# A change to a kernel

A Trainium2 kernel in Tile for eight cores. Each change is traced through the code before it is run; then its result is given, and at the end why.

## The inputs

From the reference program:

~~~python
D_MODEL = 1024
BATCH = 1
SEQ = 1024
DEPTH = 1
DEC_BATCH = 1
DEC_SEQ = 256
PAST_LEN = 128
F32 = jnp.float32
N_MIXERS = 4
EXPAND = 2
E_WIDTH = EXPAND * D_MODEL
NORM_EPS = 1e-6
CHUNK = 64
HG_DK = 128
HG_HEADS = E_WIDTH // HG_DK
HG_DV = E_WIDTH // HG_HEADS
HY_EMB = 33
HY_BANDS = (HY_EMB - 1) // 2
HY_FH = 64
HY_INNER = 2
HY_SHORT = 3
HY_FAST_DECAY = 0.3
HY_SLOW_DECAY = 1.5
HY_TARGET = 1e-2
HY_FILTER_SCALE = 0.05
RT_HEADS = 4
RT_QK = D_MODEL
RT_DK = RT_QK // RT_HEADS
RT_DV = E_WIDTH // RT_HEADS
RT_ROPE_BASE = 10000.0
LRU_CONV = 4
LRU_BLOCKS = 16
LRU_BS = E_WIDTH // LRU_BLOCKS
LRU_C = 8.0
N_HG = len(range(0, DEPTH, N_MIXERS))
N_HY = len(range(1, DEPTH, N_MIXERS))
N_RT = len(range(2, DEPTH, N_MIXERS))
N_LRU = len(range(3, DEPTH, N_MIXERS))
kernel_name = 'hybrid_bidir_interleaved_encoder'
~~~

The reference program's inputs, by name, type and shape, before any split over the cores:

~~~text
x_prompt: bfloat16 [1, 1024, 1024]
x_sample: bfloat16 [1, 256, 1024]
c_prompt: bfloat16 [1, 1024]
c_sample: bfloat16 [1, 1024]
ada_w: bfloat16 [1, 1024, 3072]
ada_b: bfloat16 [1, 3072]
norm_g: bfloat16 [1, 1024]
final_g: bfloat16 [1024]
hg_lb: bfloat16 [2, 2048]
hg_w_in: bfloat16 [1, 1024, 10240]
hg_norm_g: bfloat16 [1, 128]
hg_w_out: bfloat16 [1, 2048, 1024]
hy_w_in: bfloat16 [0, 1024, 8192]
hy_b_in: bfloat16 [0, 8192]
hy_conv_w: bfloat16 [0, 3, 6144]
hy_conv_b: bfloat16 [0, 6144]
hy_f_w1: bfloat16 [0, 33, 64]
hy_f_b1: bfloat16 [0, 64]
hy_f_w2: bfloat16 [0, 2, 64, 64]
hy_f_b2: bfloat16 [0, 2, 64]
hy_f_wout: bfloat16 [0, 64, 4096]
hy_f_freq: bfloat16 [0, 64]
hy_skip: bfloat16 [0, 2048]
hy_w_out: bfloat16 [0, 2048, 1024]
rt_w_in: bfloat16 [0, 1024, 6144]
rt_gn_g: bfloat16 [0, 2048]
rt_w_out: bfloat16 [0, 2048, 1024]
lru_w_in: bfloat16 [0, 1024, 4096]
lru_conv_w: bfloat16 [0, 4, 2048]
lru_conv_b: bfloat16 [0, 2048]
lru_gate_w: bfloat16 [0, 2, 2, 16, 128, 128]
lru_gate_b: bfloat16 [0, 2, 2, 2048]
lru_lambda: bfloat16 [0, 2, 2048]
lru_w_out: bfloat16 [0, 2048, 1024]
~~~

## The kernel

This version passes the check below. Parts that the changes do not touch are left out, as marked.

~~~python
from contextlib import ExitStack
import numpy as np
import ml_dtypes
import concourse.bass as bass
import concourse.tile as tile
from concourse import mybir
from concourse.libnrt import TRN2_NUM_CORES_PER_NODE, ArmIdentity, PhysicalAddress, get_dma_mask_from_physical
from concourse.kernels.custom_comms.mesh import tile_mesh_allgather_device, tile_mesh_alltoall_device
F32 = mybir.dt.float32
BF16 = mybir.dt.bfloat16
U16 = mybir.dt.uint16
ACT = mybir.ActivationFunctionType
ALU = mybir.AluOpType
ALL8 = ("core_a", "core_b", "hbm")
GROUPS = [list(range(8))]
D = 1024
NTOK = 1280
NBLK = 10
NCH = 20
KT = 8
QSCALE = 2.0 ** -6
ONESV = 2.0 ** 12 / 128.0
EPS = 1e-6
TGS = [(0, 256), (256, 256), (512, 512), (1024, 256)]
WGS = [(0, 512, (0, 1)), (512, 512, (2,)), (1024, 256, (3,))]
TG_OF = [0, 0, 1, 1, 2, 2, 2, 2, 3, 3]
SQ_ENG = "avavavavav"
SET_E = "natural_log_exp_and_others"
SET_S = "sigmoid_and_others"
def input_shard_spec():
    return {
        "ada_w": (None, None, ALL8),
        "ada_b": (None, ALL8),
        "hg_lb": (None, ALL8),
    }
def weave(main, side, start=0, every=1):
    side = list(side)
    for i, m in enumerate(main):
        m()
        if i >= start:
            for _ in range(every):
                if side:
                    side.pop(0)()
    for s in side:
        s()
def kernel(tc: tile.TileContext, ins: dict, outs: list) -> None:
# ... lines 47 to 59 left out
    with ExitStack() as es:
        pool = lambda name, bufs, **kw: es.enter_context(tc.tile_pool(name=name, bufs=bufs, **kw))
        cst = pool("cst", 1)
        wk = pool("wk", 2)
        wp = pool("wp", 1)
        psA = pool("psA", 3, space=bass.MemoryType.PSUM)
        psS = pool("psS", 2, space=bass.MemoryType.PSUM)
        psU = pool("psU", 2, space=bass.MemoryType.PSUM)
        psO = pool("psO", 1, space=bass.MemoryType.PSUM)
        es.enter_context(tc.manual_schedule(engines={mybir.EngineType.PE, mybir.EngineType.Activation, mybir.EngineType.DVE}))
        nc.scalar.preload_act_table_set(SET_E)
        sgp = pool("sgp", 1)
        early_es = ExitStack()
        ep = early_es.enter_context(tc.tile_pool(name="early", bufs=1))
        cT = cst.tile([128, 2, 8], BF16, name="cT")
        nc.sync.dma_start(out=cT[:, 0, :], in_=ins["c_prompt"][0, :].rearrange("(p k) -> p k", p=128))
        nc.sync.dma_start(out=cT[:, 1, :], in_=ins["c_sample"][0, :].rearrange("(p k) -> p k", p=128))
        adaw = ep.tile([128, 8, 384], BF16, name="adaw")
        nc.sync.dma_start(out=adaw[:], in_=ins["ada_w"][0].rearrange("(p k) c -> p k c", p=128))
        ident = cst.tile([128, 128], BF16, name="ident")
        nc.sync.dma_start(out=ident[:], in_=ident_d[:, :])
        vecs = cst.tile([128, 128], BF16, name="vecs")
# ... lines 82 to 86 left out
        xt = [ep.tile([128, D], BF16, name=f"x{b}") for b in range(NBLK)]
        wseg = {}
        def load_x(b0, b1):
            for b in range(b0, b1):
                src = xp[0, b * 128:(b + 1) * 128, :] if b < 8 else xs[0, (b - 8) * 128:(b - 7) * 128, :]
                nc.sync.dma_start(out=xt[b][:], in_=src)
        def load_w(sname, seg):
            w = wp.tile([128, 8, 256], BF16, name=f"w_{sname}", tag=f"w_{sname}")
            nc.sync.dma_start(
                out=w[:],
                in_=w_in[0][:, bass.ds(pid * 256 + seg * 2048, 256)].rearrange("(k p) c -> p k c", p=128),
            )
            wseg[sname] = w
# ... lines 100 to 107 left out
        mask = cst.tile([128, 2, 128], U16, name="mask")
        nc.sync.dma_start(out=mask[:], in_=mask_d[:, :, :])
        sel = cst.tile([128, 128], F32, name="sel")
        nc.sync.dma_start(out=sel[:], in_=sel_d[:, :])
        wo_v = w_out[0].rearrange("(r h p) c -> p h r c", h=2, p=128)
        wo0 = cst.tile([128, 8, D], BF16, name="wo0")
        for i in range(2):
            nc.sync.dma_start(out=wo0[:, 4 * i:4 * i + 4, :], in_=wo_v[:, 0, 4 * i:4 * i + 4, :])
        epst = cst.tile([128, 1], F32, name="epst")
        nc.vector.memset(epst[:], EPS)
        ce = cst.tile([128, 16], F32, name="ce")
# ... lines 119 to 121 left out
        cs = cst.tile([128, 2, 8], BF16, name="cs")
        nc.vector.tensor_tensor(cs[:].rearrange("p a b -> p (a b)"), ce[:], cT[:].rearrange("p a b -> p (a b)"), ALU.mult)
        aps = psS.tile([128, 8], F32, name="aps", tag="s")
# ... lines 125 to 128 left out
        vps = psS.tile([128, 128], BF16, name="vps", tag="s")
        nc.tensor.transpose(vps[:], vecs[:], ident[:])
        vv = cst.tile([128, 16], F32, name="vv")
        nc.vector.tensor_copy(vv[:], vps[:, 0:16])
        adam = cst.tile([128, 3, 2], F32, name="adam")
        nc.vector.tensor_tensor(adam[:], aps[:, 0:6].rearrange("p (a b) -> p a b", b=2),
                                vv[:, 8:11].unsqueeze(2).to_broadcast([128, 3, 2]), ALU.add)
        modr = cst.tile([128, 8, 6], F32, name="modr")
        tile_mesh_allgather_device(tc, modr[:], adam[:].rearrange("p a b -> p (a b)"), "R p f -> S p R f", replica_groups=GROUPS)
        mod = modr[:].rearrange("p r (j s) -> p (r j) s", s=2)
        amul = cst.tile([128, 8, 2], F32, name="amul")
        shf = cst.tile([128, 8, 2], F32, name="shf")
        def modulation():
            nc.vector.scalar_tensor_tensor(amul[:], mod[:, 8:16, :], 1.0, vv[:, 0:8].unsqueeze(2).to_broadcast([128, 8, 2]),
                                           ALU.add, ALU.mult)
            nc.vector.tensor_copy(shf[:], mod[:, 0:8, :])
        lbt = cst.tile([128, 4, 2], F32, name="lbt")
        lb = cst.tile([128, 2], F32, name="lb")
        oml = cst.tile([128, 2], F32, name="oml")
        noml = cst.tile([128, 2], F32, name="noml")
        ngs = cst.tile([128, 1], F32, name="ngs")
        mx, e0, e1, sm = (lbt[:, i, :] for i in range(4))
        def lower_bound_exp():
            l0, l1 = vv[:, 11:13], vv[:, 13:15]
            nc.vector.tensor_tensor(mx, l0, l1, ALU.max)
            nc.vector.tensor_tensor(e0, l0, mx, ALU.subtract)
            nc.vector.tensor_tensor(e1, l1, mx, ALU.subtract)
            nc.scalar.activation(lbt[:, 1:3, :], lbt[:, 1:3, :], ACT.Exp)
        def lower_bound():
            nc.vector.tensor_tensor(sm, e0, e1, ALU.add)
            nc.vector.reciprocal(sm, sm)
            nc.vector.tensor_tensor(lb[:], e0, sm, ALU.mult)
            nc.vector.tensor_tensor(oml[:], e1, sm, ALU.mult)
            nc.vector.tensor_scalar(noml[:], oml[:], -1.0, None, ALU.mult)
            nc.vector.tensor_scalar(ngs[:], vv[:, 15:16], 1.0 / QSCALE, None, ALU.mult)
        ps_rot = [(psA, "a"), (psS, "s"), (psU, "u"), (psO, "o")]
        rot = [0, 0, 0, 1, 1, 2, 2, 3]
        hT = [cst.tile([128, 8, n], BF16, name=f"hT{gi}") for gi, (t0, n) in enumerate(TGS)]
        dgs = {}
        ss = cst.tile([128, NBLK], F32, name="ss")
        def square(b):
            junk = ep.tile([128, D], BF16, name="junk", tag="junk", bufs=3)
            if SQ_ENG[b] == "a":
                nc.scalar.activation(junk[:], xt[b][:], ACT.Square, accum_out=ss[:, b:b + 1])
            else:
                eng = nc.vector if SQ_ENG[b] == "v" else nc.gpsimd
                eng.scalar_tensor_tensor(junk[:], xt[b][:], 1.0, xt[b][:], ALU.mult, ALU.mult, accum_out=ss[:, b:b + 1])
        mhalf = cst.tile([128, 8], F32, name="mhalf")
        nc.gpsimd.memset(mhalf[:], -0.5)
        def rstd(b0, b1, on_pool=False):
            r = ss[:, b0:b1]
            if on_pool:
                nc.gpsimd.tensor_scalar(r, r, 1.0 / D, EPS, ALU.mult, ALU.add)
                nc.gpsimd.tensor_tensor(r, r, mhalf[:, 0:b1 - b0], ALU.pow)
            else:
                nc.scalar.activation(r, r, ACT.Ln, scale=1.0 / D, bias=epst[:])
                nc.scalar.activation(r, r, ACT.Exp, scale=-0.5)
            for b in range(b0, b1):
                dg = ep.tile([128, 128], BF16, name="dg", tag="dg", bufs=10)
                nc.vector.tensor_scalar(dg[:], ident[:], ss[:, b:b + 1], None, ALU.mult)
                dgs[b] = dg
        xcnt = [0]
        def xT_group(gi, k, wide):
            t0, n = TGS[gi]
            nb = n // 128
            sq = 0 if gi < 3 else 1
            if wide:
                pp, tg = ps_rot[rot[xcnt[0] % 8]]
            else:
                pp, tg = ps_rot[(1, 1, 2, 2, 3)[xcnt[0] % 5]]
            ps = pp.tile([128, 512], F32, name="xps", tag=tg)
            xcnt[0] += 1
            for j in range(nb):
                nc.tensor.matmul(ps[:, 128 * j:128 * j + 128], lhsT=xt[t0 // 128 + j][:, 128 * k:128 * k + 128],
                                 rhs=dgs[t0 // 128 + j][:], start=True, stop=True)
            if k % 2 == 0:
                nc.scalar.activation(hT[gi][:, k, :], ps[:, 0:n], ACT.Identity, scale=amul[:, k, sq:sq + 1], bias=shf[:, k, sq:sq + 1])
            else:
                nc.vector.tensor_scalar(hT[gi][:, k, :], ps[:, 0:n], amul[:, k, sq:sq + 1], shf[:, k, sq:sq + 1], ALU.mult, ALU.add)
# ... lines 208 to 218 left out
        ones = cst.tile([128, 128], BF16, name="ones")
        nc.gpsimd.memset(ones[:], ONESV)
        rmask = cst.tile([128, 640], BF16, name="rmask")
        nc.gpsimd.memset(rmask[:], 1.0)
        nc.gpsimd.memset(rmask[:].rearrange("p (c j) -> p c j", j=32)[:, :, 0:1], 0.0)
        sgs = {(h, d): sgp.tile([128, NTOK], F32, name=f"sg{h}{d}", tag=f"sg{h}{d}") for h in range(2) for d in range(2)}
        def proj_mm(w, c0, gi):
            n = TGS[gi][1]
            ps = psA.tile([128, 512], F32, name="ps", tag="a")
            for k in range(8):
                nc.tensor.matmul(ps[:, 0:n], lhsT=w[:, k, c0:c0 + 128], rhs=hT[gi][:, k, :], start=(k == 0), stop=(k == 7))
            return ps[:, 0:n]
        def p_f(h, d, gi):
            t0, n = TGS[gi]
            ps = proj_mm(wseg["ff" if d == 0 else "fb"], 128 * h, gi)
            nc.scalar.activation(sgs[h, d][:, t0:t0 + n], ps, ACT.Sigmoid)
        def proj_wide(w, c0, wi):
            ps = psA.tile([128, 512], F32, name="ps", tag="a")
            for gi in WGS[wi][2]:
                o0, n = TGS[gi][0] - WGS[wi][0], TGS[gi][1]
                for k in range(8):
                    nc.tensor.matmul(ps[:, o0:o0 + n], lhsT=w[:, k, c0:c0 + 128], rhs=hT[gi][:, k, :], start=(k == 0), stop=(k == 7))
            return ps[:, 0:WGS[wi][1]]
        qs = {}
        def p_q(h, wi):
            t0, n, _ = WGS[wi]
            if h not in qs:
                qs[h] = sgp.tile([128, NTOK], BF16, name="qs", tag="qs")
            ps = proj_wide(wseg["q"], 128 * h, wi)
            sg = wk.tile([128, 512], F32, name="sgt", tag="sgt")
            nc.scalar.activation(sg[:, 0:n], ps, ACT.Sigmoid)
            nc.vector.scalar_tensor_tensor(qs[h][:, t0:t0 + n], ps, QSCALE, sg[:, 0:n], ALU.mult, ALU.mult)
        zr = {}
        def p_z(h, wi):
            t0, n, _ = WGS[wi]
            if h not in zr:
                zr[h] = sgp.tile([128, NTOK], F32, name=f"zr{h}", tag=f"sg0{h}")
            ps = proj_wide(wseg["z"], 128 * h, wi)
            nc.scalar.activation(zr[h][:, t0:t0 + n], ps, ACT.Copy)
        kks = {}
        def mk_kk(h, d):
            kk = sgp.tile([128, NTOK], BF16, name=f"kk{d}", tag=f"kk{d}")
            nc.scalar.activation(kk[:], sgs[h, d][:], ACT.Identity, scale=noml[:, h:h + 1], bias=oml[:, h:h + 1])
            kks[h, d] = kk
        gb = cst.tile([128, D], BF16, name="gb")
        gbs = cst.tile([128, 256], BF16, name="gbs")
        gate16 = cst.tile([128, 2, 8], BF16, name="gate16")
        gT = cst.tile([16, 128], BF16, name="gT")
        gdram = nc.dram_tensor("gate_rows", [2, 8, 128], BF16, kind="Internal")
        def gate_rows():
            nc.vector.tensor_copy(gate16[:], mod[:, 16:24, :].rearrange("p k s -> p s k"))
            gps = psS.tile([16, 128], BF16, name="gps", tag="s")
            nc.tensor.transpose(gps[:], gate16[:].rearrange("p s k -> p (s k)"), ident[:])
            nc.vector.tensor_copy(gT[:], gps[:])
            nc.sync.dma_start(out=gdram[:, :, :].rearrange("s k p -> (s k) p"), in_=gT[:])
            nc.sync.dma_start(out=gb[:], in_=gdram[0, :, :].rearrange("k p -> (k p)").partition_broadcast(128))
            for j in range(4):
                nc.sync.dma_start(out=gbs[32 * j:32 * j + 32, :],
                                  in_=gdram[1, 2 * j:2 * j + 2, :].rearrange("k p -> (k p)").partition_broadcast(32))
        nc.scalar.preload_act_table_set(SET_S)
        P = lambda fn, *a: (lambda: fn(*a))
        p_f(0, 0, 0)
        p_f(1, 0, 0)
        for k in range(8):
            xT_group(1, k, False)
        p_f(0, 1, 0)
        p_f(1, 1, 0)
        for b in range(4, 10):
            square(b)
        rstd(4, 8, True)
        rstd(8, 10, True)
        weave([P(p_f, 0, 0, 1), P(p_f, 1, 0, 1), P(p_f, 0, 1, 1), P(p_f, 1, 1, 1)],
              [P(xT_group, 2, k, False) for k in range(8)], 0, 2)
        weave([P(p_f, 0, 0, 2), P(p_f, 0, 1, 2), P(p_q, 0, 0)],
              [P(xT_group, 3, k, False) for k in range(8)], 0, 3)
        for d in range(2):
            p_f(0, d, 3)
            mk_kk(0, d)
        p_q(0, 1)
        p_q(0, 2)
        gate_rows()
        early_es.close()
        main_es = ExitStack()
        hd = main_es.enter_context(tc.tile_pool(name="hd", bufs=1, reuse_waits="tile"))
        vfull = hd.tile([128, NBLK, 256], BF16, name="vfull")
        Pb, kx, gX = [[], []], [], []
        for d in range(2):
            for h in range(2):
                p = hd.tile([128, NBLK, 128], BF16, name=f"P{h}{d}")
                nc.gpsimd.memset(p[:], 0.0)
                Pb[h].append(p)
            p = hd.tile([128, NTOK], BF16, name=f"kx{d}")
            nc.gpsimd.memset(p[:], 0.0)
            kx.append(p)
            p = hd.tile([128, NCH, 32], F32, name=f"gX{d}")
            nc.gpsimd.memset(p[:, :, 31:32] if d == 0 else p[:, :, 0:1], 0.0)
            gX.append(p)
        def p_v(b2):
            ps = psA.tile([128, 512], F32, name="ps", tag="a")
            for bb in range(2):
                b = 2 * b2 + bb
                gi = TG_OF[b]
                tl = b * 128 - TGS[gi][0]
                for k in range(8):
                    nc.tensor.matmul(ps[:, 256 * bb:256 * bb + 256], lhsT=hT[gi][:, k, tl:tl + 128], rhs=wseg["v"][:, k, :],
                                     start=(k == 0), stop=(k == 7))
            nc.scalar.activation(vfull[:, 2 * b2:2 * b2 + 2, :].rearrange("p b c -> p (b c)"), ps[:], ACT.Copy)
        fl = lambda ap: ap.rearrange("p c j -> p (c j)")
        nat = lambda t: t[:].rearrange("p (c h j) -> p h c j", h=2, j=32)
        c64 = lambda t: t[:].rearrange("p (c j) -> p c j", j=64)
        b2c = lambda t: t[:].rearrange("p (b c j) -> p b c j", c=2, j=64)
        bc64 = lambda ap: ap.unsqueeze(2).to_broadcast([128, NBLK, 64])
        def gating(h, d, res):
            sg3 = c64(sgs[h, d])
            sc, bi = oml[:, h:h + 1], lb[:, h:h + 1]
            gI = hd.tile([128, NCH, 32], F32, name="gI", tag="gI", bufs=2)
            gE = hd.tile([128, NCH], F32, name="gE", tag="gE", bufs=2)
            dd = hd.tile([128, 2, NCH, 32], F32, name="dd", tag="dd", bufs=2)
            f, l = d, 1 - d
            lr = hd.tile([128, 2, NCH], F32, name="lr", tag="lr", bufs=2)
            lq = hd.tile([128, 3, NBLK], F32, name="lq", tag="lq", bufs=2)
            x1 = hd.tile([128, NBLK, 2], BF16, name="x1", tag="x1", bufs=2)
            x2 = hd.tile([128, NBLK, 2], BF16, name="x2", tag="x2", bufs=2)
            x3 = hd.tile([128, 2, NBLK], BF16, name="x3", tag="x3", bufs=2)
            ww = hd.tile([128, NBLK], F32, name="ww", tag=f"ww{d}", bufs=2)
            two = lambda ap: ap.rearrange("p (b c) -> p b c", c=2)
            ctx = {}
            def s1():
                if d == 0:
                    nc.scalar.activation(gI[:], sg3[:, :, 32:64], ACT.Ln, scale=sc, bias=bi)
                    nc.vector.tensor_tensor_scan(fl(dd[:, 1]), rmask[:], fl(gI[:]), 0.0, ALU.mult, ALU.add)
                else:
                    nc.scalar.activation(gI[:], sg3[:, :, 0:32], ACT.Ln, scale=sc, bias=bi)
                    nc.vector.tensor_tensor_scan(fl(dd[:, 0])[:, ::-1], rmask[:], fl(gI[:])[:, ::-1], 0.0, ALU.mult, ALU.add)
            def s2():
                if d == 0:
                    nc.scalar.activation(gX[0][:, :, 0:31], sg3[:, :, 1:32], ACT.Ln, scale=sc, bias=bi)
                    nc.scalar.activation(gE[:], sg3[:, :, 0], ACT.Ln, scale=sc, bias=bi)
                    nc.vector.tensor_tensor_scan(fl(dd[:, 0])[:, ::-1], rmask[:], fl(gX[0][:])[:, ::-1], 0.0, ALU.mult, ALU.subtract)
# ... lines 358 to 366 left out
                nc.vector.tensor_tensor(lq[:, 0, :], e1b[:, :, f], wb[:, :, l], ALU.add)
                nc.vector.tensor_tensor(lq[:, 1, :], r2b[:, :, l], wb[:, :, f], ALU.add)
                nc.vector.tensor_tensor(lq[:, 2, :], wb[:, :, f], wb[:, :, l], ALU.add)
                ctx["e1"] = e1b
                ddf = dd[:].rearrange("p h c j -> p (h c j)")
                nc.vector.tensor_scalar(ddf, ddf, -86.0, 86.0, ALU.max, ALU.min)
            def s3():
                ei = hd.tile([128, NTOK], BF16, name="ei", tag="ei")
                nc.scalar.activation(nat(ei), dd[:], ACT.Exp, scale=-1.0)
                nc.scalar.activation(x1[:], ctx["e1"], ACT.Exp)
                nc.scalar.activation(x3[:], lq[:, 0:2, :], ACT.Exp)
                nc.scalar.activation(ww[:], lq[:, 2, :], ACT.Exp)
                nc.scalar.activation(x2[:], two(lr[:, 0, :]), ACT.Exp)
                kt = hd.tile([128, NTOK], BF16, name=f"kt{d}", tag=f"kt{d}")
                kb = hd.tile([128, NTOK], BF16, name=f"kb{d}", tag=f"kb{d}")
                khx = hd.tile([128, NBLK, 64], BF16, name=f"khx{d}", tag=f"khx{d}")
                nc.vector.tensor_tensor(kt[:], kks[h, d][:], ei[:], ALU.mult)
                nc.vector.tensor_tensor(b2c(kb)[:, :, f], b2c(kt)[:, :, f], bc64(x3[:, 0, :]), ALU.mult)
                nc.vector.tensor_tensor(b2c(kb)[:, :, l], b2c(kt)[:, :, l], bc64(x1[:, :, l]), ALU.mult)
                nc.gpsimd.tensor_copy(nat(kx[d])[:, d], nat(kt)[:, d])
                nc.vector.tensor_tensor(khx[:], b2c(kt)[:, :, f], bc64(x1[:, :, f]), ALU.mult)
                res.update(kt=kt, kb=kb, khx=khx, ww=ww)
            def s4():
                ee = hd.tile([128, NTOK], BF16, name="ee", tag="ee")
                nc.scalar.activation(nat(ee), dd[:], ACT.Exp)
                qt = hd.tile([128, NTOK], BF16, name=f"qt{d}", tag=f"qt{d}")
                qb = hd.tile([128, NTOK], BF16, name=f"qb{d}", tag=f"qb{d}", bufs=2)
                qhx = hd.tile([128, NBLK, 64], BF16, name=f"qhx{d}", tag=f"qhx{d}")
                nc.vector.tensor_tensor(qt[:], qs[h][:], ee[:], ALU.mult)
                nc.gpsimd.tensor_tensor(qhx[:], b2c(qt)[:, :, l], bc64(x2[:, :, l]), ALU.mult)
                nc.gpsimd.tensor_tensor(b2c(qb)[:, :, f], b2c(qt)[:, :, f], bc64(x2[:, :, f]), ALU.mult)
                nc.gpsimd.tensor_tensor(b2c(qb)[:, :, l], b2c(qt)[:, :, l], bc64(x3[:, 1, :]), ALU.mult)
                res.update(qt=qt, qb=qb, qhx=qhx)
            return [s1, s2, s3, s4]
        BG = ((0, 4), (4, 4), (8, 2))
        def att_kT(h, g):
            steps = []
            for d in range(2):
                kT = hd.tile([128, NBLK, 128], BF16, name=f"kT{d}", tag=f"kT{d}", bufs=2 - d)
                g[d]["kT"] = kT
                for b0, nb in ((8, 2), (0, 4), (4, 4)) if d == 0 else ((8, 2), (4, 4), (0, 4)):
                    def f(d=d, b0=b0, nb=nb, kT=kT):
                        tp = psS.tile([128, 512], BF16, name="tp", tag="s")
                        for j in range(nb):
                            nc.tensor.transpose(tp[:, 128 * j:128 * j + 128], g[d]["kb"][:, 128 * (b0 + j):128 * (b0 + j) + 128], ident[:])
                        nc.scalar.activation(kT[:, b0:b0 + nb, :].rearrange("p b c -> p (b c)"), tp[:, 0:128 * nb], ACT.Copy)
                    steps.append(f)
            return steps
        def att_state(h, g):
            Sp = [hd.tile([128, NBLK, 128], BF16, name=f"Sp{d}", tag=f"Sp{d}") for d in range(2)]
            for d in range(2):
                g[d]["Sp"] = Sp[d]
            steps = []
            for bls in (((8, 0, 1, 2), (9, 7, 6, 5)), ((3, 4, 5, 6), (4, 3, 2, 1))):
                def fn(bls=bls):
                    us = []
                    for d in range(2):
                        ups = psU.tile([128, 4, 128], F32, name="ups", tag="u")
                        for jj, b in enumerate(bls[d]):
                            nc.tensor.matmul(ups[:, jj], lhsT=g[d]["kT"][:, b, :], rhs=vfull[:, b, 128 * h:128 * h + 128], start=True, stop=True)
                        us.append(ups)
                    for i in range(4):
                        for d in range(2):
                            b = bls[d][i]
                            U = us[d][:, i, :]
                            if b in ((0, 8) if d == 0 else (7, 9)):
                                nc.vector.tensor_copy(Sp[d][:, b, :], U)
                            else:
                                prv = b - 1 if d == 0 else b + 1
                                nc.vector.scalar_tensor_tensor(Sp[d][:, b, :], Sp[d][:, prv, :], g[d]["ww"][:, b:b + 1], U, ALU.mult, ALU.add)
                steps.append(fn)
            return steps
        half = lambda ap, hf: ap.rearrange("p (c h j) -> p h c j", h=2, j=32)[:, hf]
        def att_scores(h, g):
            steps = []
            for d in range(2):
                for b0, nb in ((8, 2), (0, 4), (4, 4)):
                    def f(b0=b0, nb=nb, d=d):
                        f, l = d, 1 - d
                        sp = psS.tile([128, 512], F32, name="sps", tag="s")
                        for j in range(nb):
                            b = b0 + j
                            spb = sp[:, 128 * j:128 * j + 128]
                            for keys, hf in ((g[d]["kt"], 1 - d), (kx[d], d)):
                                for c in range(2):
                                    cs_ = slice(128 * b + 64 * c, 128 * b + 64 * c + 64)
                                    hs = slice(128 * b + 64 * c + 32 * hf, 128 * b + 64 * c + 32 * hf + 32)
                                    nc.tensor.matmul(spb[64 * c:64 * c + 64, 64 * c + 32 * hf:64 * c + 32 * hf + 32],
                                                     lhsT=keys[:, cs_], rhs=g[d]["qt"][:, hs], start=True, stop=True, skip_group_check=True)
                            sl_ = slice(128 * b + 64 * l, 128 * b + 64 * l + 64)
                            sf_ = slice(128 * b + 64 * f, 128 * b + 64 * f + 64)
                            cr = [(f, l, g[d]["khx"][:, b, :], g[d]["qhx"][:, b, :]),
                                  (l, f, g[d]["kb"][:, sl_], g[d]["qb"][:, sf_])]
                            for (rc_, cc_, lh, rh) in (cr if f == 0 else cr[::-1]):
                                nc.tensor.matmul(spb[64 * rc_:64 * rc_ + 64, 64 * cc_:64 * cc_ + 64], lhsT=lh, rhs=rh,
                                                 start=True, stop=True, skip_group_check=True)
                        nc.vector.copy_predicated(Pb[h][d][:, b0:b0 + nb, :], mask[:, d, :].unsqueeze(1).to_broadcast([128, nb, 128]), sp[:, 0:128 * nb].rearrange("p (b c) -> p b c", c=128))
                    steps.append(f)
            return steps
        og = [cst.tile([128, 8, 160], BF16, name=f"og{h}") for h in range(2)]
        def og_view(h, b0, nb):
            return og[h][:, b0:b0 + nb, 0:128] if b0 < 8 else og[h][:, :, 128:160]
        def att_out(h, g, zg, banks):
            steps = []
            for i, (b0, nb) in enumerate(((8, 2), (0, 4), (4, 4))):
                n = 128 * nb
                pp, tg = banks[i]
                st = {}
                def fo_(b0=b0, nb=nb, n=n, pp=pp, tg=tg, st=st):
                    ops = pp.tile([128, 512], F32, name="ops", tag=tg)
                    for j in range(nb):
                        b = b0 + j
                        mms = []
                        for d in range(2):
                            mms.append((128 * j, 128, vfull[:, b, 128 * h:128 * h + 128], Pb[h][d][:, b, :]))
                        for d in range(2):
                            if b not in ((0, 8) if d == 0 else (7, 9)):
                                prv = b - 1 if d == 0 else b + 1
                                mms.append((128 * j, 128, g[d]["Sp"][:, prv, :], g[d]["qb"][:, 128 * b:128 * b + 128]))
                        for i, (o0, w, l, r) in enumerate(mms):
                            nc.tensor.matmul(ops[:, o0:o0 + w], lhsT=l, rhs=r, start=(i == 0), stop=(i == len(mms) - 1), skip_group_check=True)
                    o2 = wk.tile([128, 512], BF16, name="o2", tag="o2")
                    nc.scalar.activation(o2[:, 0:n], ops[:, 0:n], ACT.Square)
                    st.update(ops=ops, o2=o2)
                def fn_(b0=b0, nb=nb, n=n, st=st):
                    ms = psS.tile([128, 512], F32, name="ms", tag="s")
                    nc.tensor.matmul(ms[:, 0:n], lhsT=ones[:], rhs=st["o2"][:, 0:n], start=True, stop=True)
                    lnm = wk.tile([128, 512], F32, name="lnm", tag="sgt")
                    nc.scalar.activation(lnm[:, 0:n], ms[:, 0:n], ACT.Ln, bias=epst[:])
                    rs = wk.tile([128, 512], BF16, name="rs", tag="rs")
                    nc.scalar.activation(rs[:, 0:n], lnm[:, 0:n], ACT.Exp, scale=-0.5)
                    t = 128 if b0 < 8 else 32
                    v3 = lambda ap: ap.rearrange("p (s t) -> p s t", t=t)
                    if zg is None:
                        nc.vector.tensor_tensor(og_view(h, b0, nb), v3(st["ops"][:, 0:n]), v3(rs[:, 0:n]), ALU.mult)
                    else:
                        nc.vector.tensor_tensor(og_view(h, b0, nb), v3(st["oz"][:, 0:n]), v3(rs[:, 0:n]), ALU.mult)
                def fz_(b0=b0, n=n, st=st):
                    oz = wk.tile([128, 512], BF16, name="oz", tag="oz")
                    nc.vector.tensor_tensor(oz[:, 0:n], st["ops"][:, 0:n], zg()[:, 128 * b0:128 * b0 + n], ALU.mult)
                    st.update(oz=oz)
                steps.append((fo_, fn_, fz_ if zg is not None else (lambda: None)))
            return steps
        nc.scalar.preload_act_table_set(SET_E)
        gA, gB = [{}, {}], [{}, {}]
        g0, g1 = gating(0, 0, gA[0]), gating(0, 1, gA[1])
        g0[0]()
        g0[1]()
        p_z(0, 0)
        g1[0]()
        g1[1]()
        p_z(0, 1)
        p_z(0, 2)
        g0[2]()
        p_z(1, 0)
        g0[3]()
        p_z(1, 1)
        g1[2]()
        p_z(1, 2)
        g1[3]()
        nc.scalar.preload_act_table_set(SET_S)
        zgs = {}
        def z_gate(h):
            zs = hd.tile([128, NTOK], BF16, name="zs", tag="zs")
            nc.scalar.activation(zs[:], zr[h][:], ACT.Sigmoid)
            zg = hd.tile([128, NTOK], BF16, name=f"zg{h}")
            nc.vector.scalar_tensor_tensor(zg[:], zr[h][:], ngs[:], zs[:], ALU.mult, ALU.mult)
            zgs[h] = zg
        kTA, scA = att_kT(0, gA), att_scores(0, gA)
        p_f(1, 0, 2)
        kTA[0]()
        kTA[1]()
        kTA[2]()
        p_f(1, 0, 3)
        mk_kk(1, 0)
        p_f(1, 1, 2)
        scA[0]()
        scA[1]()
        scA[2]()
        p_f(1, 1, 3)
        mk_kk(1, 1)
        kTA[3]()
        kTA[4]()
        kTA[5]()
        p_q(1, 0)
        scA[3]()
        scA[4]()
        scA[5]()
        z_gate(0)
        p_q(1, 1)
        p_q(1, 2)
        z_gate(1)
        nc.scalar.preload_act_table_set(SET_E)
        stA = att_state(0, gA)
        outA = att_out(0, gA, lambda: zgs[0], ((psO, "o"), (psA, "a"), (psA, "a")))
        g0, g1 = gating(1, 0, gB[0]), gating(1, 1, gB[1])
        kTB, scB = att_kT(1, gB), att_scores(1, gB)
        g0[0]()
        g0[1]()
        p_v(0)
        g1[0]()
        g1[1]()
        p_v(1)
        p_v(2)
        g0[2]()
        p_v(3)
        g0[3]()
        p_v(4)
        stA[0]()
        kTB[0]()
        kTB[1]()
        kTB[2]()
        stA[1]()
        g1[2]()
        for f_ in scB[0:3]:
            f_()
        outA[0][0]()
        outA[0][2]()
        outA[1][0]()
        outA[1][2]()
        g1[3]()
        outA[0][1]()
        outA[2][0]()
        outA[2][2]()
        outA[1][1]()
        kTB[3]()
        kTB[4]()
        kTB[5]()
        outA[2][1]()
        rc = [cst.tile([128, 8, 160], BF16, name=f"rc{h}") for h in range(2)]
        tile_mesh_alltoall_device(tc, rc[0][:], og[0][:], replica_groups=GROUPS)
        wo1 = []
        for i, tg in enumerate(("ff", "fb", "q", "v")):
            w = wp.tile([128, 2, D], BF16, name=f"wo1_{i}", tag=f"w_{tg}")
            nc.sync.dma_start(out=w[:], in_=wo_v[:, 1, 2 * i:2 * i + 2, :])
            wo1.append(w)
        wsel = lambda h, R: wo0[:, R, :] if h == 0 else wo1[R // 2][:, R % 2, :]
        yp = {}
        def op_prompt(h, R):
            if not yp:
                for hf in range(2):
                    yp[hf] = psA.tile([128, 512], F32, name="ps", tag="a")
            for hf in range(2):
                nc.tensor.matmul(yp[hf][:], lhsT=rc[h][:, R, 0:128], rhs=wsel(h, R)[:, 512 * hf:512 * hf + 512],
                                 start=(h == 0 and R == 0), stop=(h == 1 and R == 7))
        def op_sample(h):
            if "s" not in yp:
                yp["s"] = psA.tile([128, 512], F32, name="ps", tag="a")
            for R in range(8):
                for j in range(4):
                    nc.tensor.matmul(yp["s"][32 * j:32 * j + 32, 0:256], lhsT=rc[h][:, R, 128:160], rhs=wsel(h, R)[:, 256 * j:256 * j + 256],
                                     start=(h == 0 and R == 0), stop=(h == 1 and R == 7), skip_group_check=True)
        stB = att_state(1, gB)
        outB = att_out(1, gB, lambda: zgs[1], ((psO, "o"), (psU, "u"), (psU, "u")))
        fill = [P(op_prompt, 0, R) for R in range(8)] + [P(op_sample, 0)]
        def fpop(n):
            for _ in range(n):
                if fill:
                    fill.pop(0)()
        stB[0]()
        for f_ in scB[3:6]:
            f_()
        stB[1]()
        o0, o1, o2_ = outB
        o0[0](); o0[2](); o1[0](); o1[2](); o0[1](); o2_[0](); o2_[2](); fpop(2); o1[1](); fpop(2); o2_[1]()
        fpop(9)
        tile_mesh_alltoall_device(tc, rc[1][:], og[1][:], replica_groups=GROUPS)
        main_es.close()
        lt = es.enter_context(tc.tile_pool(name="late", bufs=1, reuse_waits="tile"))
        xown = lt.tile([128, D], BF16, name="xown")
        nc.sync.dma_start(out=xown[:], in_=xp[0][bass.ds(pid * 128, 128), :])
        xsown = lt.tile([128, 256], BF16, name="xsown")
        fing = lt.tile([128, D], BF16, name="fing")
        nc.sync.dma_start(out=fing[:], in_=ins["final_g"][:].partition_broadcast(128))
        fings = lt.tile([128, 256], BF16, name="fings")
# ... lines 642 to 645 left out
        yr = lt.tile([128, 1280], F32, name="yr")
        fo = lt.tile([128, 1280], BF16, name="fo")
        fss = lt.tile([128, 4], F32, name="fss")
        every = lt.tile([128, 7, 1280], BF16, name="every")
        nc.gpsimd.memset(every[:], 0.0)
        junk = lt.tile([128, D], BF16, name="junk")
        yf = lt.tile([128, 1280], F32, name="yf")
# ... lines 653 to 660 left out
        sps = psS.tile([128, 512], F32, name="sps", tag="s")
# ... lines 662 to 701 left out
~~~

## The check

Each version is built for the chip and then run in the instruction-level simulator with its race detector on. The run must end, and the outputs must be finite and agree with the reference within bounds. A version can fail by a data race, a semaphore race, a deadlock, NaN or inf, wrong values, a read of memory that it has not written, or a refusal by the build. The simulator fills memory that was never written with NaN and refuses most reads of bytes that still belong to an earlier tile. Tile gives a tile its slot at its first write; tiles of one tag take their slots in the order in which the code first writes them, while other ready work may be reordered; a deadlock over slots is found when the kernel is built. The race detector takes semaphore waits and drains, with what follows from them, as order. Queue order serves between TensorE's matmuls and transposes, except in the row-tile case below; on another engine it does not order a compute instruction's write after an earlier compute instruction's read, whatever the distance. It also counts as data races, when nothing orders them, two engines on one PSUM bank and 32-partition quadrant, reads included; two matmuls from different row tiles of one tiling mode into one bank and quadrant; and two Pool instructions in which different Q7 cores both read or both write the same 16 partitions, the cores being counted from each operand's start partition. A wait on an engine's compute instruction covers its earlier compute instructions. Most reads of SBUF or PSUM bytes last written under another tensor's name are refused, padding included.

## Change 1, to the kernel above

~~~diff
--- before.py
+++ after.py
@@ -163,7 +163,7 @@
             nc.vector.tensor_scalar(ngs[:], vv[:, 15:16], 1.0 / QSCALE, None, ALU.mult)
         ps_rot = [(psA, "a"), (psS, "s"), (psU, "u"), (psO, "o")]
         rot = [0, 0, 0, 1, 1, 2, 2, 3]
-        hT = [cst.tile([128, 8, n], BF16, name=f"hT{gi}") for gi, (t0, n) in enumerate(TGS)]
+        hT = [cst.tile([128, 8, n], BF16, name=f"hT{gi}", tag=f"hT{gi}") for gi, (t0, n) in enumerate(TGS)]
         dgs = {}
         ss = cst.tile([128, NBLK], F32, name="ss")
         def square(b):
@@ -243,22 +243,31 @@
         def p_q(h, wi):
             t0, n, _ = WGS[wi]
             if h not in qs:
-                qs[h] = sgp.tile([128, NTOK], BF16, name="qs", tag="qs")
+                qs[h] = hd.tile([128, NTOK], BF16, name=f"qs{h}")
             ps = proj_wide(wseg["q"], 128 * h, wi)
-            sg = wk.tile([128, 512], F32, name="sgt", tag="sgt")
-            nc.scalar.activation(sg[:, 0:n], ps, ACT.Sigmoid)
-            nc.vector.scalar_tensor_tensor(qs[h][:, t0:t0 + n], ps, QSCALE, sg[:, 0:n], ALU.mult, ALU.mult)
+            nc.scalar.activation(qs[h][:, t0:t0 + n], ps, ACT.Copy, scale=QSCALE)
+        def q_gate(h):
+            sm_ = hd.tile([128, NTOK], BF16, name="sgm", tag="sgm", bufs=2)
+            nc.scalar.activation(sm_[:], qs[h][:], ACT.Sigmoid, scale=1.0 / QSCALE)
+            nc.gpsimd.tensor_tensor(qs[h][:], qs[h][:], sm_[:], ALU.mult)
         zr = {}
         def p_z(h, wi):
             t0, n, _ = WGS[wi]
             if h not in zr:
-                zr[h] = sgp.tile([128, NTOK], F32, name=f"zr{h}", tag=f"sg0{h}")
+                zr[h] = sgp.tile([128, NTOK], BF16, name=f"zr{h}", tag=f"sg0{h}")
             ps = proj_wide(wseg["z"], 128 * h, wi)
             nc.scalar.activation(zr[h][:, t0:t0 + n], ps, ACT.Copy)
+        def z_gate(h):
+            sm_ = hd.tile([128, NTOK], BF16, name="sgm", tag="sgm", bufs=2)
+            nc.scalar.activation(sm_[:], zr[h][:], ACT.Sigmoid)
+            nc.gpsimd.tensor_tensor(zr[h][:], zr[h][:], sm_[:], ALU.mult)
         kks = {}
-        def mk_kk(h, d):
-            kk = sgp.tile([128, NTOK], BF16, name=f"kk{d}", tag=f"kk{d}")
-            nc.scalar.activation(kk[:], sgs[h, d][:], ACT.Identity, scale=noml[:, h:h + 1], bias=oml[:, h:h + 1])
+        def mk_kk(h, d, eng):
+            kk = sgp.tile([128, NTOK], BF16, name=f"kk{h}{d}")
+            if eng == "a":
+                nc.scalar.activation(kk[:], sgs[h, d][:], ACT.Identity, scale=noml[:, h:h + 1], bias=oml[:, h:h + 1])
+            else:
+                nc.vector.tensor_scalar(kk[:], sgs[h, d][:], noml[:, h:h + 1], oml[:, h:h + 1], ALU.mult, ALU.add)
             kks[h, d] = kk
         gb = cst.tile([128, D], BF16, name="gb")
         gbs = cst.tile([128, 256], BF16, name="gbs")
@@ -281,22 +290,30 @@
         p_f(1, 0, 0)
         for k in range(8):
             xT_group(1, k, False)
+        square(4)
+        square(5)
         p_f(0, 1, 0)
+        square(6)
+        square(7)
         p_f(1, 1, 0)
-        for b in range(4, 10):
-            square(b)
         rstd(4, 8, True)
+        square(8)
+        square(9)
         rstd(8, 10, True)
         weave([P(p_f, 0, 0, 1), P(p_f, 1, 0, 1), P(p_f, 0, 1, 1), P(p_f, 1, 1, 1)],
-              [P(xT_group, 2, k, False) for k in range(8)], 0, 2)
-        weave([P(p_f, 0, 0, 2), P(p_f, 0, 1, 2), P(p_q, 0, 0)],
-              [P(xT_group, 3, k, False) for k in range(8)], 0, 3)
-        for d in range(2):
-            p_f(0, d, 3)
-            mk_kk(0, d)
-        p_q(0, 1)
-        p_q(0, 2)
-        gate_rows()
+              [P(xT_group, 2, k, False) for k in range(8)], 0, 3)
+        weave([P(p_f, 0, 0, 2), P(p_f, 0, 1, 2)],
+              [P(xT_group, 3, k, False) for k in range(8)], 0, 4)
+        p_f(0, 0, 3)
+        mk_kk(0, 0, "v")
+        p_f(0, 1, 3)
+        mk_kk(0, 1, "v")
+        p_f(1, 0, 2)
+        p_f(1, 0, 3)
+        mk_kk(1, 0, "v")
+        p_f(1, 1, 2)
+        p_f(1, 1, 3)
+        mk_kk(1, 1, "v")
         early_es.close()
         main_es = ExitStack()
         hd = main_es.enter_context(tc.tile_pool(name="hd", bufs=1, reuse_waits="tile"))
@@ -332,7 +349,7 @@
             sg3 = c64(sgs[h, d])
             sc, bi = oml[:, h:h + 1], lb[:, h:h + 1]
             gI = hd.tile([128, NCH, 32], F32, name="gI", tag="gI", bufs=2)
-            gE = hd.tile([128, NCH], F32, name="gE", tag="gE", bufs=2)
+            gE = hd.tile([128, NCH], F32, name="gE", tag="gE", bufs=3)
             dd = hd.tile([128, 2, NCH, 32], F32, name="dd", tag="dd", bufs=2)
             f, l = d, 1 - d
             lr = hd.tile([128, 2, NCH], F32, name="lr", tag="lr", bufs=2)
@@ -384,25 +401,27 @@
                 nc.vector.tensor_tensor(b2c(kb)[:, :, f], b2c(kt)[:, :, f], bc64(x3[:, 0, :]), ALU.mult)
                 nc.vector.tensor_tensor(b2c(kb)[:, :, l], b2c(kt)[:, :, l], bc64(x1[:, :, l]), ALU.mult)
                 nc.gpsimd.tensor_copy(nat(kx[d])[:, d], nat(kt)[:, d])
-                nc.vector.tensor_tensor(khx[:], b2c(kt)[:, :, f], bc64(x1[:, :, f]), ALU.mult)
+                nc.gpsimd.tensor_tensor(khx[:], b2c(kt)[:, :, f], bc64(x1[:, :, f]), ALU.mult)
                 res.update(kt=kt, kb=kb, khx=khx, ww=ww)
             def s4():
-                ee = hd.tile([128, NTOK], BF16, name="ee", tag="ee")
+                ee = hd.tile([128, NTOK], BF16, name="ee", tag="ee", bufs=2)
                 nc.scalar.activation(nat(ee), dd[:], ACT.Exp)
+                ctx["ee"] = ee
+            def s5():
                 qt = hd.tile([128, NTOK], BF16, name=f"qt{d}", tag=f"qt{d}")
                 qb = hd.tile([128, NTOK], BF16, name=f"qb{d}", tag=f"qb{d}", bufs=2)
                 qhx = hd.tile([128, NBLK, 64], BF16, name=f"qhx{d}", tag=f"qhx{d}")
-                nc.vector.tensor_tensor(qt[:], qs[h][:], ee[:], ALU.mult)
+                nc.vector.tensor_tensor(qt[:], qs[h][:], ctx["ee"][:], ALU.mult)
                 nc.gpsimd.tensor_tensor(qhx[:], b2c(qt)[:, :, l], bc64(x2[:, :, l]), ALU.mult)
                 nc.gpsimd.tensor_tensor(b2c(qb)[:, :, f], b2c(qt)[:, :, f], bc64(x2[:, :, f]), ALU.mult)
                 nc.gpsimd.tensor_tensor(b2c(qb)[:, :, l], b2c(qt)[:, :, l], bc64(x3[:, 1, :]), ALU.mult)
                 res.update(qt=qt, qb=qb, qhx=qhx)
-            return [s1, s2, s3, s4]
+            return [s1, s2, s3, s4, s5]
         BG = ((0, 4), (4, 4), (8, 2))
         def att_kT(h, g):
             steps = []
             for d in range(2):
-                kT = hd.tile([128, NBLK, 128], BF16, name=f"kT{d}", tag=f"kT{d}", bufs=2 - d)
+                kT = hd.tile([128, NBLK, 128], BF16, name=f"kT{d}", tag=f"kT{d}", bufs=1)
                 g[d]["kT"] = kT
                 for b0, nb in ((8, 2), (0, 4), (4, 4)) if d == 0 else ((8, 2), (4, 4), (0, 4)):
                     def f(d=d, b0=b0, nb=nb, kT=kT):
@@ -418,23 +437,19 @@
                 g[d]["Sp"] = Sp[d]
             steps = []
             for bls in (((8, 0, 1, 2), (9, 7, 6, 5)), ((3, 4, 5, 6), (4, 3, 2, 1))):
-                def fn(bls=bls):
-                    us = []
-                    for d in range(2):
+                for d in range(2):
+                    def fn(bl=bls[d], d=d):
                         ups = psU.tile([128, 4, 128], F32, name="ups", tag="u")
-                        for jj, b in enumerate(bls[d]):
+                        for jj, b in enumerate(bl):
                             nc.tensor.matmul(ups[:, jj], lhsT=g[d]["kT"][:, b, :], rhs=vfull[:, b, 128 * h:128 * h + 128], start=True, stop=True)
-                        us.append(ups)
-                    for i in range(4):
-                        for d in range(2):
-                            b = bls[d][i]
-                            U = us[d][:, i, :]
+                        for i, b in enumerate(bl):
+                            U = ups[:, i, :]
                             if b in ((0, 8) if d == 0 else (7, 9)):
                                 nc.vector.tensor_copy(Sp[d][:, b, :], U)
                             else:
                                 prv = b - 1 if d == 0 else b + 1
                                 nc.vector.scalar_tensor_tensor(Sp[d][:, b, :], Sp[d][:, prv, :], g[d]["ww"][:, b:b + 1], U, ALU.mult, ALU.add)
-                steps.append(fn)
+                    steps.append(fn)
             return steps
         half = lambda ap, hf: ap.rearrange("p (c h j) -> p h c j", h=2, j=32)[:, hf]
         def att_scores(h, g):
@@ -463,7 +478,7 @@
                         nc.vector.copy_predicated(Pb[h][d][:, b0:b0 + nb, :], mask[:, d, :].unsqueeze(1).to_broadcast([128, nb, 128]), sp[:, 0:128 * nb].rearrange("p (b c) -> p b c", c=128))
                     steps.append(f)
             return steps
-        og = [cst.tile([128, 8, 160], BF16, name=f"og{h}") for h in range(2)]
+        og = [cst.tile([128, 8, 160], BF16, name="og0"), None]
         def og_view(h, b0, nb):
             return og[h][:, b0:b0 + nb, 0:128] if b0 < 8 else og[h][:, :, 128:160]
         def att_out(h, g, zg, banks):
@@ -497,95 +512,90 @@
                     nc.scalar.activation(rs[:, 0:n], lnm[:, 0:n], ACT.Exp, scale=-0.5)
                     t = 128 if b0 < 8 else 32
                     v3 = lambda ap: ap.rearrange("p (s t) -> p s t", t=t)
-                    if zg is None:
-                        nc.vector.tensor_tensor(og_view(h, b0, nb), v3(st["ops"][:, 0:n]), v3(rs[:, 0:n]), ALU.mult)
-                    else:
-                        nc.vector.tensor_tensor(og_view(h, b0, nb), v3(st["oz"][:, 0:n]), v3(rs[:, 0:n]), ALU.mult)
+                    nc.vector.scalar_tensor_tensor(og_view(h, b0, nb), v3(st["oz"][:, 0:n]), ngs[:], v3(rs[:, 0:n]), ALU.mult, ALU.mult)
                 def fz_(b0=b0, n=n, st=st):
                     oz = wk.tile([128, 512], BF16, name="oz", tag="oz")
-                    nc.vector.tensor_tensor(oz[:, 0:n], st["ops"][:, 0:n], zg()[:, 128 * b0:128 * b0 + n], ALU.mult)
+                    nc.vector.tensor_tensor(oz[:, 0:n], st["ops"][:, 0:n], zg[:, 128 * b0:128 * b0 + n], ALU.mult)
                     st.update(oz=oz)
-                steps.append((fo_, fn_, fz_ if zg is not None else (lambda: None)))
+                steps.append((fo_, fn_, fz_))
             return steps
         nc.scalar.preload_act_table_set(SET_E)
         gA, gB = [{}, {}], [{}, {}]
-        g0, g1 = gating(0, 0, gA[0]), gating(0, 1, gA[1])
-        g0[0]()
-        g0[1]()
+        a0, a1 = gating(0, 0, gA[0]), gating(0, 1, gA[1])
+        b0_, b1_ = gating(1, 0, gB[0]), gating(1, 1, gB[1])
+        kTA, kTB = att_kT(0, gA), att_kT(1, gB)
+        a0[0]()
+        a0[1]()
+        p_q(0, 0)
+        a1[0]()
+        a1[1]()
+        p_q(0, 1)
+        p_q(0, 2)
+        gate_rows()
+        a0[2]()
+        p_q(1, 0)
+        a0[3]()
+        p_q(1, 1)
+        p_q(1, 2)
+        a1[2]()
         p_z(0, 0)
-        g1[0]()
-        g1[1]()
+        a1[3]()
         p_z(0, 1)
-        p_z(0, 2)
-        g0[2]()
-        p_z(1, 0)
-        g0[3]()
-        p_z(1, 1)
-        g1[2]()
-        p_z(1, 2)
-        g1[3]()
-        nc.scalar.preload_act_table_set(SET_S)
-        zgs = {}
-        def z_gate(h):
-            zs = hd.tile([128, NTOK], BF16, name="zs", tag="zs")
-            nc.scalar.activation(zs[:], zr[h][:], ACT.Sigmoid)
-            zg = hd.tile([128, NTOK], BF16, name=f"zg{h}")
-            nc.vector.scalar_tensor_tensor(zg[:], zr[h][:], ngs[:], zs[:], ALU.mult, ALU.mult)
-            zgs[h] = zg
-        kTA, scA = att_kT(0, gA), att_scores(0, gA)
-        p_f(1, 0, 2)
         kTA[0]()
         kTA[1]()
         kTA[2]()
-        p_f(1, 0, 3)
-        mk_kk(1, 0)
-        p_f(1, 1, 2)
+        p_z(0, 2)
+        b0_[0]()
+        p_z(1, 0)
+        b0_[1]()
+        kTA[3]()
+        p_z(1, 1)
+        kTA[4]()
+        kTA[5]()
+        p_z(1, 2)
+        nc.scalar.preload_act_table_set(SET_S)
+        q_gate(0)
+        p_v(0)
+        q_gate(1)
+        p_v(1)
+        a0[4]()
+        a1[4]()
+        z_gate(0)
+        p_v(2)
+        z_gate(1)
+        p_v(3)
+        nc.scalar.preload_act_table_set(SET_E)
+        stA, scA = att_state(0, gA), att_scores(0, gA)
+        outA = att_out(0, gA, zr[0], ((psO, "o"), (psA, "a"), (psA, "a")))
+        b1_[0]()
+        b1_[1]()
+        p_v(4)
+        b0_[2]()
+        stA[0]()
         scA[0]()
         scA[1]()
         scA[2]()
-        p_f(1, 1, 3)
-        mk_kk(1, 1)
-        kTA[3]()
-        kTA[4]()
-        kTA[5]()
-        p_q(1, 0)
+        b0_[3]()
+        stA[1]()
         scA[3]()
         scA[4]()
         scA[5]()
-        z_gate(0)
-        p_q(1, 1)
-        p_q(1, 2)
-        z_gate(1)
-        nc.scalar.preload_act_table_set(SET_E)
-        stA = att_state(0, gA)
-        outA = att_out(0, gA, lambda: zgs[0], ((psO, "o"), (psA, "a"), (psA, "a")))
-        g0, g1 = gating(1, 0, gB[0]), gating(1, 1, gB[1])
-        kTB, scB = att_kT(1, gB), att_scores(1, gB)
-        g0[0]()
-        g0[1]()
-        p_v(0)
-        g1[0]()
-        g1[1]()
-        p_v(1)
-        p_v(2)
-        g0[2]()
-        p_v(3)
-        g0[3]()
-        p_v(4)
-        stA[0]()
+        b0_[4]()
+        stA[2]()
+        b1_[2]()
+        stA[3]()
+        b1_[3]()
         kTB[0]()
         kTB[1]()
         kTB[2]()
-        stA[1]()
-        g1[2]()
-        for f_ in scB[0:3]:
-            f_()
+        b1_[4]()
         outA[0][0]()
         outA[0][2]()
+        stB, scB = att_state(1, gB), att_scores(1, gB)
         outA[1][0]()
         outA[1][2]()
-        g1[3]()
         outA[0][1]()
+        stB[0]()
         outA[2][0]()
         outA[2][2]()
         outA[1][1]()
@@ -593,7 +603,9 @@
         kTB[4]()
         kTB[5]()
         outA[2][1]()
-        rc = [cst.tile([128, 8, 160], BF16, name=f"rc{h}") for h in range(2)]
+        stB[1]()
+        rc = [cst.tile([128, 8, 160], BF16, name=f"rc{h}", tag=f"hT{h}") for h in range(2)]
+        og[1] = cst.tile([128, 8, 160], BF16, name="og1", tag="hT3")
         tile_mesh_alltoall_device(tc, rc[0][:], og[0][:], replica_groups=GROUPS)
         wo1 = []
         for i, tg in enumerate(("ff", "fb", "q", "v")):
@@ -616,17 +628,18 @@
                 for j in range(4):
                     nc.tensor.matmul(yp["s"][32 * j:32 * j + 32, 0:256], lhsT=rc[h][:, R, 128:160], rhs=wsel(h, R)[:, 256 * j:256 * j + 256],
                                      start=(h == 0 and R == 0), stop=(h == 1 and R == 7), skip_group_check=True)
-        stB = att_state(1, gB)
-        outB = att_out(1, gB, lambda: zgs[1], ((psO, "o"), (psU, "u"), (psU, "u")))
+        outB = att_out(1, gB, zr[1], ((psO, "o"), (psU, "u"), (psU, "u")))
         fill = [P(op_prompt, 0, R) for R in range(8)] + [P(op_sample, 0)]
         def fpop(n):
             for _ in range(n):
                 if fill:
                     fill.pop(0)()
-        stB[0]()
+        stB[2]()
+        for f_ in scB[0:3]:
+            f_()
+        stB[3]()
         for f_ in scB[3:6]:
             f_()
-        stB[1]()
         o0, o1, o2_ = outB
         o0[0](); o0[2](); o1[0](); o1[2](); o0[1](); o2_[0](); o2_[2](); fpop(2); o1[1](); fpop(2); o2_[1]()
         fpop(9)
~~~

### Trace

1. Hunks in order.
 - `hT` gets explicit tags `hT{gi}`.
 - `p_q` writes scaled `qs{h}` in pool `hd` with Copy. New `q_gate` and `z_gate` use tag `sgm` (bufs 2) and a Pool multiply. `zr` becomes BF16. `mk_kk` gains an engine argument and names `kk{h}{d}`.
 - `square`, `rstd`, `p_f` and `mk_kk` are reordered; `p_q` and `gate_rows` move later.
 - `gE` bufs 3; `khx` moves to Pool; `ee` bufs 2; `s4` is split into `s4` and `s5`.
 - `kT` bufs 1; `att_state` yields four steps, one per block list and direction.
 - `og[1]` is allocated late on `hT3`; `rc` on `hT0` and `hT1`. `ngs` moves into `fn_`.
 - The main sequence is rewritten with `a0`, `a1`, `b0_`, `b1_`; `stB` and `scB` are split around the first exchange.

2. The new `p_q`. It names `hd`, which is assigned after `early_es.close()`. The first call is now `p_q(0, 0)` after `a0[1]()`, well past that assignment. `qs[h]` receives columns 0..511, 512..1023 and 1024..1279, so all 1280 are written before `q_gate(h)` reads them: p_q(0,·) and p_q(1,·) all precede the gates. Values: Copy times 2^-6, then Sigmoid with scale 64, then the product, the same function as before.

3. Pool legality. `q_gate` and `z_gate` multiply SBUF tiles only, and `khx` on Pool reads `kt` and `x1`, both SBUF. The Trainium skill's PSUM page bars GpSimd from PSUM only, so these operands are legal. `sgm`: four tiles over two slots; `z_gate(0)` needs the slot of `q_gate(0)`, whose last reader is a Pool multiply with no dependence on `z_gate`. That closes.

4. `zr` on `sg0{h}`. `zr[0]` takes `sg00` from `sgs[0,0]`. The last printed readers are `mk_kk(0, 0, "v")` and `a0[0]`, `a0[1]`; `p_z(0, 0)` follows `a1[2]`. `zr[1]` takes `sg01` from `sgs[0,1]`, read last in `a1[0]`, `a1[1]`. Part of `s2` is left out, but it sits inside those steps. The BF16 tile is smaller than the slot. No cycle.

5. `kk` now has no tag. Four tiles are live together. Untagged `hd.tile(..., name=f"P{h}{d}")` tiles from one variable `p` in a bufs-1 pool are also all live together, so the slot must follow the given name. Growth of two BF16 rows in `sgp` is small; the whole SBUF total cannot be formed from printed lines.

6. `kT` with bufs 1. `kTB[0]` first writes the h=1 `kT0`. Readers of the h=0 `kT0` are `stA[0]` and `stA[2]`, and of `kT1` `stA[1]` and `stA[3]`; all four stand before `kTB[0]()`. Closed by that order.

7. `Sp` with bufs 1. `stB[0]()` first writes the h=1 `Sp0` before `outA[2][0]()` reads the h=0 `Sp0`. Does DVE block PE? PE issues the `ups` matmuls of `stB[0]` into psU, free after `stA[2]` and `stA[3]`, then `outA[2][0]`, which needs a psA slot, held only by `outA[1]` among three. It needs no later DVE result, so PE runs ahead, the old `Sp0` is released, and DVE proceeds. No cycle here.

8. Rotating tiles of `gating`, per tag with h=0 then h=1. `dd` bufs 2: `b0_[0]` takes the slot of `a0`, last read by `a0[3]`, earlier. `x2`, `x3` bufs 2: written in `b0_[2]`, with the h=0, d=0 tiles last read in `a0[4]`, earlier. `ee` bufs 2: `b0_[3]` follows `a0[4]`. These close.

9. `kt{d}` has no bufs in a bufs-1 pool: `kt = hd.tile([128, NTOK], BF16, name=f"kt{d}", tag=f"kt{d}")`. `b0_[2]` is `s3` of `gating(1, 0, gB[0])`, so it writes the h=1 `kt0` by `nc.vector.tensor_tensor(kt[:], kks[h, d][:], ei[:], ALU.mult)`. Who still reads the h=0 `kt0`? `att_scores(0, gA)`, d=0, has `for keys, hf in ((g[d]["kt"], 1 - d), (kx[d], d))`, in `scA[0]`, `scA[1]`, `scA[2]`. The new order is:
 `b0_[2]()`, `stA[0]()`, `scA[0]()`, `scA[1]()`, `scA[2]()`.
 So the second `kt0` is written before the readers of the first, over one slot. Previously `g0[2]()` of h=1 came after every `scA`.

10. Can the order still resolve as in step 7? The DVE write must wait until the h=0 tile is released, that is, until PE has done the `scA[0..2]` matmuls. PE passes `p_v(4)` and `stA[0]` (a psU slot is free). What does `scA[0]` need? `lhsT=keys[:, cs_]` with `keys = kx[0]`. `kx[d]` is one fixed tile, not rotated. In `b0_[2]`, `nc.gpsimd.tensor_copy(nat(kx[d])[:, d], nat(kt)[:, d])` writes half of it from the h=1 `kt0`. That copy is traced before `scA[0]`, so `scA[0]` has a true dependence on it.
 The chain is then: h=1 `kt0` write waits for release of h=0 `kt0`; release waits for `scA[0]`; `scA[0]` waits for the Pool copy into `kx[0]`; the copy waits for the h=1 `kt0` write. This is a cycle whatever the engine order.

11. A second chain, without `kx`. `scA[0..2]` each take a psS slot (`sp`, tag "s", bufs 2). `scA[2]` needs the slot of `scA[0]`, freed by `nc.vector.copy_predicated`. DVE is in the `manual_schedule` set, and that instruction stands behind the blocked `kt0` write. So `scA[2]` cannot run and the h=0 `kt0` cannot be released. `kb0`, also one slot and read in the same steps, would block likewise.

12. Could `scA` have been meant to read h=1 keys? No: `g[d]["kt"]` is the gA tile. Were the slot doubled, the `kx[0]` overwrite alone would give h=0 scores keys of h=1, a values fault; it is met only behind the cycle. `b1_[2]` (d=1) stands after `scA[3..5]`, so d=1 is sound.

13. Remaining places. `rc[0]` in `hT0` and `rc[1]` in `hT1` need 2560 bytes each, against 4096 for a [8,256] BF16 tile; `og1` in `hT3` likewise. The last `hT` reader is `p_v(4)`, earlier. `og[1]` is read through the list at call time, after assignment. The operands of `ngs` in `fn_` are SBUF. Nothing faster fails here.

14. Weighing. The slot cycle on `kt0` holds on every schedule, since it consists of data dependences and a single slot, and a slot deadlock is found while the kernel is built, before any value is computed. The overwrite of `kx[0]` ranks second. The forecast is a deadlock at `b0_[2]` against `scA[0..2]`.

Verdict before the run: it deadlocks (chance of passing: 3 in 100).

### Result

The version deadlocked.

~~~text
concourse.bass_interp.DeadlockException: Deadlock detected!
Tile kt0_1086 (needed by I-1089, InstTensorTensor from kernel.py::400) is waiting for a slot of tag 'kt0' (without tag= or offset=, a tile's tag is its name) of pool 'hd' (bufs=1); all of that tag's slots are held by kt0_763.
Tile ei_1262 (needed by I-1263, InstActivation from kernel.py::392) is waiting for a slot of tag 'ei' (without tag= or offset=, a tile's tag is its name) of pool 'hd' (bufs=1); all of that tag's slots are held by ei_1080.
If the tiles on a line above must be live at the same time, raise bufs= for their tag or give some of them another tag.
Core 0, ins I-1090, InstTensorTensor from kernel.py::401 deadlocked waiting for instruction I-1089, InstTensorTensor from kernel.py::400 to complete in instruction I-1090
Core 0, ins I-1091, InstTensorTensor from kernel.py::402 deadlocked waiting for instruction I-1089, InstTensorTensor from kernel.py::400 to complete in instruction I-1091
Core 0, ins I-1091, InstTensorTensor from kernel.py::402 deadlocked waiting for instruction I-1090, InstTensorTensor from kernel.py::401 to start in instruction I-1091
Core 0, ins I-1092, InstTensorCopy from kernel.py::403 deadlocked waiting for instruction I-1089, InstTensorTensor from kernel.py::400 to complete in instruction I-1092
Core 0, ins I-1093, InstTensorTensor from kernel.py::404 deadlocked waiting for instruction I-1089, InstTensorTensor from kernel.py::400 to complete in instruction I-1093
Core 0, ins I-1099, InstTensorCopy from kernel.py::448 deadlocked waiting for instruction I-1091, InstTensorTensor from kernel.py::402 to start in instruction I-1099
Core 0, ins I-1100, InstTensorCopy from kernel.py::448 deadlocked waiting for instruction I-1099, InstTensorCopy from kernel.py::448 to start in instruction I-1100
Core 0, ins I-1101, InstTensorScalarPtr from kernel.py::451 deadlocked waiting for instruction I-1100, InstTensorCopy from kernel.py::448 to complete in instruction I-1101
[cut]
~~~

## Trying a fix

Steps 9 and 10 found this: `kt0_1086` is the h=1 tile that I-1089 of `b0_[2]()` writes, and `kt0_763` the h=0 tile. `ei_1262` follows behind `ei_1080`. Moving `b0_[2]()` below `scA[2]()` also guards `kx[0]`; doubling `kt0` would not. The message is cut.

~~~diff
--- before.py
+++ after.py
@@ -571,9 +571,9 @@
         b1_[1]()
         p_v(4)
-        b0_[2]()
         stA[0]()
         scA[0]()
         scA[1]()
         scA[2]()
+        b0_[2]()
         b0_[3]()
         stA[1]()
~~~

All readers of the h=0 `kt0`, `kb0`, `khx0` and `kx[0]` now precede their rewrites, and `scA[2]` finds its psS slot freed by DVE work ahead of the wait. `kTB[0]` still follows `b0_[2]`. No tile is added. The remaining risks are `stB[0]` waiting on the old `Sp0` until `outA[2][0]`, which closes because PE runs ahead, and the receive buffers placed in the `hT` slots. Chance of passing: 82 in 100.

The patched version passed the check.

The run confirms the order: with `b0_[2]()` below `scA[2]()`, the build completes and the values pass, though the patched version was not run on a chip. The two edits form one move, which cures the fault for the check. It gives up issuing the `s3` of h=1 ahead of `stA[0]` and `scA[0..2]`. The `Sp0` wait and the `hT` slots named as risks passed too.

## Why change 1 failed

The rule comes from the code and the message: with one slot, a new tile's first write waits for the old tile's last reader, so that reader must not need this write or, on an engine in the `manual_schedule` set, anything queued behind it. Before the change, `g0[2]()` of h=1 came after all six `scA` calls, which protected both `kt0` and `kx[0]`. `stB[0]()` may still precede `outA[2][0]()` over the single `Sp0` slot, because that reader can run while the write waits.

On a chip. The build stops while the instructions are being ordered, so no program exists and nothing reaches a chip.

The trace in hindsight. The forecast was right. Step 9 decided it, by setting the order of `b0_[2]()` and `scA[0]()` against one `kt0` slot; step 10 closed the cycle through `kx[0]`. The printed part of the message shows the held `kt0` slot and the copy I-1092 waiting for I-1089; that `scA[0]` waits for that copy is read from the code.

Step 5 is false in "Growth of two BF16 rows in `sgp`": two `kk` rows are added but the `qs` row moves to `hd`, so the net is one row, 2560 bytes. Its inference that the slot follows the given name is settled by the message: "without tag= or offset=, a tile's tag is its name".

Step 1 is false in that `scB` is split around the first exchange: only `stB` is, and all six steps of `scB` are called after it. Step 4 rests partly on the left-out part of `s2`. Step 12's doubled slot must be read as covering `kb0` too: with `kt0` alone doubled, the `kb0` write would still hold DVE, and `scA[2]` would still lack its psS slot, as in step 11. Its second fault, h=0 scores with h=1 keys, was not run; the patched version does not have it, because `b0_[2]()` follows `scA[2]()`.

To carry over. When calls of per-head stages are reordered, list for each single-slot tag, and for each fixed tile rewritten per head such as `kx`, the old head's last reader, and check that the new head's first write is issued after it; for a single-slot tag an earlier write is safe only if that reader can run while the write waits.
